# A change to a kernel

A Trainium2 kernel in Tile. Each change is traced through the code before it is run; then its result is given, and at the end why.

## The inputs

From the reference program:

~~~python
D_MODEL = 1024
BATCH = 1
SEQ = 1024
DEPTH = 1
N_META = 16
CHUNK = 128
META_PAD = CHUNK - N_META
RET_HEADS = 4
RET_DK = 128
RET_DV = 256
ATT_HEADS = 8
ATT_GROUPS = 2
ATT_HD = 128
WINDOW = 128
ROPE_THETA = 10000.0
EPS = 1e-6
NEG_INF = -1e30
RET_QK = RET_HEADS * RET_DK
RET_V = RET_HEADS * RET_DV
ATT_Q = ATT_HEADS * ATT_HD
ATT_KV = ATT_GROUPS * ATT_HD
IN_SPLIT = (RET_QK, RET_QK, RET_V, RET_V, ATT_Q, ATT_KV, ATT_KV, ATT_Q, D_MODEL, D_MODEL)
D_IN = 2 * RET_QK + 2 * RET_V + 2 * ATT_Q + 2 * ATT_KV + 2 * D_MODEL
kernel_name = "hybrid_retention_swa_encoder_block"
_drawn_inputs = setup_inputs
def setup_inputs(seed: int = 0) -> dict:
    key = jax.random.key(seed)
    ks = jax.random.split(key, 12)
    f32 = jnp.float32
    nrm = jax.random.normal
    base_decay = jnp.log(2.0 ** (5.0 + jnp.arange(RET_HEADS, dtype=f32)) - 1.0)
    return {
        "x": nrm(ks[0], (BATCH, SEQ, D_MODEL), f32),
        "meta_tokens": nrm(ks[1], (N_META, D_MODEL), f32),
        "pre_norm_w": 1.0 + 0.02 * nrm(ks[2], (DEPTH, D_MODEL), f32),
        "w_in": nrm(ks[3], (DEPTH, D_MODEL, D_IN), f32) * D_MODEL ** -0.5,
        "ret_decay_fwd": base_decay[None] + 0.1 * nrm(ks[4], (DEPTH, RET_HEADS), f32),
        "ret_decay_bwd": base_decay[None] + 0.1 * nrm(ks[5], (DEPTH, RET_HEADS), f32),
        "ret_norm_w": 1.0 + 0.02 * nrm(ks[6], (DEPTH, RET_V), f32),
        "w_ret_branch": nrm(ks[7], (DEPTH, RET_V, D_MODEL), f32) * RET_V ** -0.5,
        "attn_sink": 0.5 * nrm(ks[8], (DEPTH, ATT_HEADS), f32),
        "w_attn_branch": nrm(ks[9], (DEPTH, ATT_Q, D_MODEL), f32) * ATT_Q ** -0.5,
        "w_out": nrm(ks[10], (DEPTH, D_MODEL, D_MODEL), f32) * D_MODEL ** -0.5,
        "post_norm_w": 1.0 + 0.02 * nrm(ks[11], (DEPTH, D_MODEL), f32),
    }
def setup_inputs(seed=0):
    import zlib
    import numpy as np
    out = dict(_drawn_inputs(seed))
    spreads = {}
    factors = {}
    for name, (base, spread) in spreads.items():
        noise = np.random.default_rng([zlib.crc32(name.encode()), seed]).standard_normal(out[name].shape)
        drawn = base * np.exp(spread * noise) if base else spread * noise
        out[name] = __import__('jax').numpy.asarray(drawn.astype(out[name].dtype))
    for name, factor in factors.items():
        out[name] = (out[name] * factor).astype(out[name].dtype)
    return out
~~~

## The kernel

This version passes the check below. Parts that the changes do not touch are left out, as marked.

~~~python
from contextlib import ExitStack
import concourse.bass as bass
import concourse.tile as tile
from concourse import mybir
from concourse._compat import with_exitstack
F32 = mybir.dt.float32
R = mybir.dt.float32r
AF = mybir.ActivationFunctionType
ALU = mybir.AluOpType
D = 1024
SEQ = 1024
NM = 16
T = NM + SEQ
P = 128
KT = D // P
NB = SEQ // P
NH = 4
EPS = 1e-6
SCALE = 128 ** -0.5
# ... lines 20 to 25 stand in the diff
U_AK, U_AV, U_AQ, U_AG = 12, 13, 14, 18
U_GR, U_GA = 22, 26
def cols(c):
    return (0, NM) if c == 0 else (NM + P * (c - 1), NM + P * c)
@with_exitstack
def block_kernel(ctx: ExitStack, tc: tile.TileContext, x0, xT, x, meta, w_in, w_rb, w_ab, w_out, post_w,
                 rope, tab, out):
    nc = tc.nc
    PSUM = bass.MemoryType.PSUM
    keep = ctx.enter_context(tc.tile_pool(name="keep", bufs=1))
    edge = ctx.enter_context(tc.tile_pool(name="edge", bufs=1, side="right"))
    w_stack = ExitStack()
    wp = w_stack.enter_context(tc.tile_pool(name="wp", bufs=1, side="right"))
# ... lines 39 to 44 left out
    oTr_d = dram.tile([KT, P, SEQ], F32, tag="oTr", name="oTr_d")
    oTa_d = dram.tile([KT, P, SEQ], F32, tag="oTa", name="oTa_d")
    rows_d = dram.tile([T], F32, tag="rows", name="rows_d")
    mx_d = dram.tile([KT, P, SEQ], F32, tag="mx", name="mx_d")
    tg_d = dram.tile([2 * KT, P, SEQ], F32, tag="tg", name="tg_d")
    e_d = {(u, p): dram.tile([P, 512], F32, tag=f"e{u}{p}", name=f"e{u}_{p}") for u in PRE for p in PRE[u]}
    xs_d = [dram.tile([4, P, 2, 512], F32, tag=f"xs{i}", name=f"xs{i}") for i in range(2)]
    pre_d = {n: [dram.tile([P, 4, 512], F32, tag=f"pre{n}{s}", name=f"pre{n}{s}") for s in range(2)]
             for n in ("T1", "T2", "T3", "T4")}
# ... lines 54 to 60 left out
    def follow(*ins):
        st = ExitStack()
        for i in ins:
            st.enter_context(tc.issue_after(i))
        return st
    def pool_hi(o, i):
        return nc.gpsimd.tensor_scalar(o, i, 1.0, 1.0, op0=ALU.mult, op1=ALU.mult).ins
    def dve_lo(o, i, hi):
        return nc.vector.tensor_tensor(o, i, hi.bitcast(F32), ALU.subtract).ins
    vec = keep.tile([P, 2 * KT], F32, name="vec")
    nsink = edge.tile([P, 24], F32, name="nsink")[:, 0:8]
    dtab = keep.tile([P, 28], F32, name="dtab")
# ... lines 73 to 79 stand in the diff
        for s, t in enumerate(raw):
            asked[:] = [nc.sync.dma_start(t, src[u, :, 4 * s:4 * s + 4, :]).ins]
        return raw
    asked = []
    def halves_w(u):
        hi, lo = [], []
        def split(t, act):
            h, l = (wp.tile([P, 4, 256], R, tag=f"w{x}", bufs=4, name=f"w{x}{u}_{len(hi)}") for x in "hl")
            if act:
                nc.scalar.copy(h, t)
            else:
                pool_hi(h, t)
            hi.append(h)
            lo.append(l)
            return dve_lo(l, t, h)
        return split, ((lambda k, a, b: hi[k // 4][:, k % 4, a:b]), (lambda k, a, b: lo[k // 4][:, k % 4, a:b]))
    def load_w(src, u, act=False):
        split, w = halves_w(u)
# ... lines 98 to 106 stand in the diff
        for k in range(KT):
            mm3(t[:, 0:b - a], wh(k, m0, m0 + P), wl(k, m0, m0 + P), xh[k][:, a:b], xl[k][:, a:b],
                k == 0, k == KT - 1, True)
# ... lines 110 to 121 stand in the diff
        a, b = cols(c)
        t = pj(name)
        if c == 0:
            for k in range(KT):
                nc.tensor.matmul(t[0:48, 0:256], xm[:, k, 0:48], wh(k, 0, 256), start=k == 0, stop=False,
                                 skip_group_check=True)
                nc.tensor.matmul(t[0:NM, 0:256], xm[:, k, 0:NM], wl(k, 0, 256), start=False, stop=k == KT - 1,
                                 skip_group_check=True)
            nc.scalar.copy(mt, t[32:32 + NM, 0:256])
            nc.vector.tensor_tensor(mt, t[0:NM, 0:256], mt, ALU.add)
            return mt
        for k in range(KT):
            mm3(t[0:b - a, 0:256], xh[k][:, a:b], xl[k][:, a:b], wh(k, 0, 256), wl(k, 0, 256), k == 0, k == KT - 1)
        return t
    ra_stack = ExitStack()
    ra = ra_stack.enter_context(tc.tile_pool(name="ra", bufs=1, reuse_waits="tile"))
    ident = ra.tile([P, P], F32, name="ident")
    cr = ra.tile([P, T], F32, name="cr")
    sr = ra.tile([P, T], F32, name="sr")
    def rope_late(t, a, b, o, nm):
        n = b - a
        m = ra.tile([P, 512], F32, tag="m", bufs=4, name=f"m_{nm}")
        nc.vector.tensor_tensor(m[:, 0:n], t[:, 0:n], sr[:, a:b], ALU.mult)
        nc.vector.tensor_tensor(o[:, 0:n], t[:, 0:n], cr[:, a:b], ALU.mult)
        for r in (0, 64):
            nc.gpsimd.dma_start(o[64 - r:128 - r, 0:n], m[r:r + 64, 0:n], accum_op=ALU.add)
    def rope_evac(t, a, b, o, nm):
        n = b - a
        m1, m2 = (ra.tile([P, 512], F32, tag="m", bufs=4, name=f"m{i}_{nm}") for i in (1, 2))
        nc.vector.tensor_tensor(m1[:, 0:n], t[:, 0:n], cr[:, a:b], ALU.mult)
        nc.vector.tensor_tensor(m2[64:128, 0:n], t[0:64, 0:n], sr[0:64, a:b], ALU.mult)
        rot = nc.vector.tensor_tensor(m2[0:64, 0:n], t[64:128, 0:n], sr[64:128, a:b], ALU.mult).ins
# ... lines 154 to 161 stand in the diff
    ecst, ex = (ra.tile([P, 28], F32, name=n) for n in ("ecst", "ex"))
    sumsq, ms, r2 = (ra.tile([P, 9], F32, name=n) for n in ("sumsq", "ms", "r2"))
    qd = ra.tile([P, 2 * NH, NB], F32, name="qd")
    kdr = ra.tile([P, 2 * NH, 9], F32, name="kdr")
    nc.vector.memset(warm, 0.0)
    def exponentials(dect):
        v = nc.vector
        v.memset(ecst, 2.718281828459045)
# ... lines 170 to 172 left out
    def decays():
        v = nc.vector
        v.tensor_scalar(e2, e, 2.0, None, op0=ALU.add)
# ... lines 176 to 179 left out
    def decay_series(js):
        for j in js:
            t = nc.vector.scalar_tensor_tensor(acc, acc, 1.0 / j, ss, op0=ALU.add, op1=ALU.mult)
        return t.ins
    def decay_exponents(idx):
        v = nc.vector
        v.scalar_tensor_tensor(acc, acc, 1.0, s_, op0=ALU.add, op1=ALU.mult)
        v.scalar_tensor_tensor(lg, acc, -2.0, lg, op0=ALU.mult, op1=ALU.add)
# ... lines 188 to 194 left out
    def decay_table(hs):
        for h in hs:
            t = ra.tile([P, P], F32, tag="rw", bufs=3, name=f"dd{h}")
            nc.vector.tensor_scalar(t, tabt[:, 2 * P:3 * P], lg[:, 4 + h:5 + h], None, op0=ALU.mult)
            nc.vector.scalar_tensor_tensor(t, tabt[:, P:2 * P], lg[:, h:h + 1], t, op0=ALU.mult, op1=ALU.add)
            nc.scalar.activation(DT[:, h], t, AF.Exp)
    qk = {}
    def evac_qk0(*pieces):
        if 0 not in qk:
            qk[0] = [], ra.tile([P, 4, 272], F32, tag="kp", bufs=2, name="kr0")
        q, kt = qk[0]
        for i in pieces:
# ... lines 207 to 209 left out
            else:
                o = ra.tile([P, 512], F32, tag="q", bufs=6, name=f"qr0_{i}")
                q.append(o)
            rot = rope_evac(t, a, b, o, f"qk0_{i}")
        return rot
    with tc.tile_pool(name="setup", bufs=1, reuse_waits="tile") as st:
        head = st.tile([P, 40 + T], F32, name="head")
        dect, idx = head[:, 16:24], head[:, 24:29]
        xr = [head[:, 40:]] + [st.tile([P, T], F32, tag="xr", bufs=KT - 1, name=f"xr{k}") for k in range(1, KT)]
        wt = [], []
        raws = []
        for i in range(2):
            raws.append(keep.tile([P, 4, 256], F32, tag="wr", bufs=2, name=f"wr0_{i}"))
            for j, lst in enumerate(wt):
                lst.append(wp.tile([P, 4, 256], R, tag="wl" if j else "wh", bufs=4, name=f"w0_{i}_{j}"))
# ... lines 225 to 236 left out
        nc.sync.dma_start(head[:, 568:], x0[:, 568:])
        w0_part(1, 2)()
        nc.sync.dma_start(xr[1], xT[1])
        third = w0_part(2, 4)
        nc.sync.dma_start(xr[2], xT[2])
        nc.sync.dma_start(xr[3], xT[3])
        fifth = w0_part(4, 8)
        for k in range(4, KT):
# ... lines 245 to 256 stand in the diff
            for m0, a, b, o in outs:
                mm3(o[:, 0:b - a], w0[0](k, m0, m0 + P), w0[1](k, m0, m0 + P), xh[k][:, a:b], xl[k][:, a:b],
                    k == 0, k == KT - 1)
        between = {1: lambda: third(), 2: decays, 3: lambda: fifth(), 4: lambda: decay_series((15, 13, 11, 9)),
                   5: lambda: decay_series((7, 5, 3)), 6: lambda: decay_exponents(idx)}
        done = None
        for k in range(KT):
            t = xr[k]
            parts = [(0, 528), (528, T)] if k == 0 else [(0, T)]
            nw = vec[:, k:k + 1] if k else head[:, 0:1]
            for a, b in parts:
                high = nc.scalar.activation(xh[k][:, a:b], t[:, a:b], AF.Copy, scale=nw).ins
                with tc.issue_after(done) if done is not None and k > 2 else ExitStack():
                    low = nc.vector.scalar_tensor_tensor(xl[k][:, a:b], t[:, a:b], nw,
                                                         xh[k][:, a:b].bitcast(F32), op0=ALU.mult,
                                                         op1=ALU.subtract).ins
                if k + a == 0:
                    with follow(low):
                        nc.vector.tensor_copy(vec, head[:, 0:2 * KT])
# ... lines 276 to 284 left out
        with follow(low):
            nc.vector.tensor_scalar(nsink, head[:, 29:37], -1.0, None, op0=ALU.mult)
            nc.vector.tensor_copy(rnw, vec[:, KT:2 * KT])
            done = pack_meta()
        split, wv0 = halves_w(U_V)
        raw = fetch_w(w_in, U_V)
        with follow(done):
            for t in raw:
                done = split(t, True)
        for c in range(9):
            a, b = cols(c)
            t = st.tile([P, D if c < 7 else T], F32, tag="xn" if c < 7 else "xr", bufs=7 if c < 7 else KT - 1,
                        name=f"xn{c}")[:, 0:D]
            with follow(asked[0]):
                nc.sync.dma_start(t[0:b - a], meta if c == 0 else x[a - NM:b - NM])
# ... lines 300 to 305 left out
        vmeta0 = ra.tile([P, 272], F32, tag="ak", bufs=2, name="vmeta0")[0:NM, 0:256]
        first = [projT(wv0, 0, "pv0_0", vmeta0), projT(wv0, 1, "pv0_1"), projT(wv0, 2, "pv0_2")]
    with tc.issue_after(rotated):
        turned = evac_qk0(4)
    with tc.issue_after(turned):
        nc.vector.memset(ms, 1.0)
        nc.vector.tensor_scalar(ms[0:NM, 0:1], sumsq[0:NM, 0:1], 1.0 / D, EPS, op0=ALU.mult, op1=ALU.add)
        nc.vector.tensor_scalar(ms[:, 1:9], sumsq[:, 1:9], 1.0 / D, EPS, op0=ALU.mult, op1=ALU.add)
        nc.vector.reciprocal(r2, ms)
        nc.vector.tensor_scalar(r2, r2, SCALE, None, op0=ALU.mult)
        nc.vector.tensor_tensor(kdr[:, :, 1:9], r2[:, 1:9].unsqueeze(1).to_broadcast([P, 2 * NH, NB]),
                                dtab[:, 0:8].unsqueeze(2).to_broadcast([P, 2 * NH, NB]), ALU.mult)
# ... lines 318 to 324 stand in the diff
        nc.sync.dma_start(rbc, rows_d.partition_broadcast(P))
    def turn_factors(a, b):
        for t in (cr, sr):
            nc.vector.tensor_tensor(t[:, a:b], t[:, a:b], rbc[:, a:b], ALU.mult)
    def kd_(i, c, n):
        return kdr[0:n, i, c:c + 1]
    def qdf(h, c):
        return qd[:, h, c - 1:c]
    def qdb(h, c):
        return qd[:, NH + h, c - 1:c]
# ... lines 335 to 340 left out
    vah = va.tile([P, NB, 256], R, name="vah")
    vm = va.tile([P, 256], R, name="vm")
    vmt = va.tile([NM, 256], F32, name="vmt")
    r_stack = ExitStack()
    rp = r_stack.enter_context(tc.tile_pool(name="rp", bufs=1, reuse_waits="tile"))
    def gen_qk(h):
        w = load_w(w_in, U_QK + h)
        q, kt = [], ra.tile([P, 4, 272], F32, tag="kp", bufs=2, name=f"kr{h}")
# ... lines 349 to 353 left out
        for i, (a, b) in enumerate(HALVES):
            t = yield from proj(w, 0, a, b, f"pq{h}_{i}")
            o = ra.tile([P, 512], F32, tag="q", bufs=6, name=f"qr{h}_{i}")
            rope_late(t, a, b, o, f"q{h}_{i}")
            q.append(o)
            yield
    pend = []
    def retention(h, fill, begin=lambda: None):
# ... lines 362 to 364 left out
        if h == NH - 1:
            wak.append(load_w(w_in, U_AK, True))
        vmeta = rp.tile([NM, 256], F32, tag="vmeta", bufs=2, name=f"vmeta{h}")
# ... lines 368 to 372 left out
        def ksl(c):
            if c == 0:
                return kt[:, 0, 0:NM]
            i = (c - 1) // 2
            o = P * ((c - 1) % 2) + (NM if i == 0 else 0)
            return kt[:, i, o:o + P]
        def stage1(c):
            n = NM if c == 0 else P
            pv = first.pop(0) if first else projT(wv, c, f"pv{h}_{c}", vmeta)
            vh = rp.tile([P, 256], R, tag="vh", bufs=4, name=f"vh{h}_{c}")
            vl = rp.tile([P, 256], R, tag="vl", bufs=4, name=f"vl{h}_{c}")
# ... lines 384 to 390 left out
            for d in ("f", "b"):
                if d == "f" and c > 7 or d == "b" and c < 2:
                    continue
                sc = kd_(h, c, n) if d == "f" else kd_(NH + h, c, n)
                a = rp.tile([P, P], R, tag="kh" + d, bufs=2, name=f"kh{d}{h}_{c}")
                b = rp.tile([P, P], R, tag="kl" + d, bufs=2, name=f"kl{d}{h}_{c}")
# ... lines 397 to 401 left out
            if c > 0:
                sd = rp.tile([P, P], F32, tag="sd", bufs=3, name=f"sd{h}_{c}")
                a = rp.tile([P, P], R, tag="sh", bufs=3, name=f"sh{h}_{c}")
                b = rp.tile([P, P], R, tag="sl", bufs=3, name=f"sl{h}_{c}")
# ... lines 406 to 410 left out
        def split_state(sr_, nm):
            a = rp.tile([P, 256], R, tag="Sh", bufs=2, name=f"Sh{nm}")
            b = rp.tile([P, 256], R, tag="Sl", bufs=2, name=f"Sl{nm}")
            state["S"] = pool_hi(a, sr_)
            dve_lo(b, sr_, a)
            return a, b
        def stage2(c):
            n, vh, vl, kd, s = st1.pop(c)
            if c > 0:
# ... lines 420 to 425 left out
                nc.vector.scalar_tensor_tensor(o, pa[:, 256:512], qdf(h, c), o, op0=ALU.mult, op1=ALU.add)
            if kd:
                pk = p2(f"pkv{h}_{c}")
            if "f" in kd:
                a, b = kd["f"]
                mm3(pk[:, 0:256], a[0:n], b[0:n], vh[0:n], vl[0:n], True, True)
                new = rp.tile([P, 256], F32, tag="S", bufs=2, name=f"Sf{h}_{c}")
                if c == 0:
                    nc.vector.tensor_copy(new, pk[:, 0:256])
                else:
                    nc.vector.scalar_tensor_tensor(new, state["f"], cdf(h), pk[:, 0:256], op0=ALU.mult, op1=ALU.add)
# ... lines 437 to 447 left out
        for i in range(2):
            qh.append(rp.tile([P, 512], R, tag="qh", bufs=2, name=f"qh{h}_{i}"))
            ql.append(rp.tile([P, 512], R, tag="ql", bufs=2, name=f"ql{h}_{i}"))
            pool_hi(qh[i], q[i])
            dve_lo(ql[i], q[i], qh[i])
        for c in range(9):
            if 0 < c < 8:
                stage1(c + 1)
            if c == 1:
                while pend:
                    pend.pop(0)()
            if h == 0 and c == 4:
                pins.extend((state["v"], state["vl"], state["S"]))
            if h == NH - 1 and c == 1:
                pre_fetch(6)
            if h == NH - 1 and c == 2:
                with tc.issue_after(state["vl"]):
                    pre_sums(6)
            if h == NH - 1 and c in (4, 6):
                fill(KT)
            if h == NH - 1 and 1 < c < 6:
                with tc.issue_after(state["vl"]):
                    turn_factors(*PIECES[c - 2])
# ... lines 471 to 476 stand in the diff
        ost = [None]
        def finish(c):
            o = op[c - 1]
            to = p1(f"to{h}_{c}")
            for e_ in range(2):
                latest[:] = [nc.tensor.transpose(to[:, P * e_:P * e_ + P], o[:, P * e_:P * e_ + P], ident).ins]
            if c % 2 == 0:
                ost[0] = rp.tile([P, 2, 256], F32, tag="ost", bufs=2, name=f"ost{h}_{c}")
            w0 = P * ((c - 1) % 2)
            for e_ in range(2):
                nc.scalar.activation(ost[0][:, e_, w0:w0 + P], to[:, P * e_:P * e_ + P], AF.Copy,
                                     scale=rnw[:, 2 * h + e_:2 * h + e_ + 1])
# ... lines 489 to 491 left out
        for c in range(NB, 0, -1):
            o = op[c - 1]
            if c > 1:
                nxt = kvb[c - 1]
                if c < NB:
                    nxt = rp.tile([P, 256], F32, tag="S", bufs=2, name=f"Sb{h}_{c}")
                    nc.vector.scalar_tensor_tensor(nxt, state["b"], cdb(h), kvb[c - 1], op0=ALU.mult, op1=ALU.add)
                state["b"] = nxt
                state["bs", c - 1] = split_state(nxt, f"b{h}_{c}")
            if c < NB:
# ... lines 502 to 504 left out
                nc.vector.scalar_tensor_tensor(o, pb[:, 0:256], qdb(h, c), o, op0=ALU.mult, op1=ALU.add)
# ... lines 506 to 510 left out
            near = nc.vector.tensor_scalar(rs, mv[:, 1:2], EPS, None, op0=ALU.add).ins
            nc.gpsimd.tensor_tensor(rs, rs, mhalf[:, 0:1], ALU.pow)
# ... lines 513 to 517 left out
            if c < 8:
                with ExitStack() as behind:
                    for p in pins:
                        behind.enter_context(tc.issue_after(p))
                    fill(KT)
# ... lines 523 to 541 left out
    def split_q(hp, e_, i):
        o = aq[hp][e_, i]
        h, l = (aw.tile([P, 512], R, tag=f"aq{t}", bufs=4, name=f"aq{t}{hp}_{i}{e_}") for t in "hl")
        nc.scalar.copy(h, o)
        dve_lo(l, o, h)
        aqs[hp, e_, i] = h, l
    def fetch_aq(hp):
        raw = fetch_w(w_in, U_AQ + hp)
        split, wq[hp] = halves_w(U_AQ + hp)
        begun["q", hp] = lambda s: split(raw[s], True)
    def fetch_ak():
        raw = fetch_w(w_in, U_AK)
        split, w_ = halves_w(U_AK)
        wak.append(w_)
        begun["k", 1] = lambda s: split(raw[s], True)
# ... lines 557 to 559 left out
    def gen_aq(hp, i, es=(0, 1)):
# ... lines 561 to 565 left out
        for e_ in es:
            t = yield from proj(wq[hp], P * e_, a, b, f"paq{hp}_{i}{e_}")
            o = ra.tile([P, 512], F32, tag="q", bufs=6, name=f"aq{hp}_{i}{e_}")
            rope_late(t, a, b, o, f"aq{hp}_{i}{e_}")
            aq[hp][e_, i] = o
# ... lines 571 to 574 left out
    def keys(g, i):
        if not i:
            kT[g] = [ra.tile([P, 4, 272], R, tag="kp", bufs=2, name=f"kT{s}{g}") for s in "hl"]
        kh, kl = kT[g]
        o = rotated_k.pop((g, i))
        s = NM if i == 0 else 0
        nc.scalar.copy(kh[:, i, 0:256], o[:, s:s + 256])
        dve_lo(kl[:, i, 0:256], o[:, s:s + 256], kh[:, i, 0:256])
        if i == 0:
            for j in range(4):
                nc.scalar.copy(kh[:, j, 256:272], o[:, 0:NM])
                dve_lo(kl[:, j, 256:272], o[:, 0:NM], kh[:, j, 256:272])
    def gen_ak(g, pieces_=range(4)):
        if not wak:
            wak.append(load_w(w_in, U_AK))
        for i in pieces_:
            a, b = PIECES[i]
            t = yield from proj(wak[0], P * g, a, b, f"pak{g}_{i}")
            o = rotated_k[g, i] = ra.tile([P, 272], F32, tag="ak", bufs=2, name=f"akr{g}_{i}")
# ... lines 594 to 601 left out
    SUMS = ("T1", (0, 0), (0, 1), (0, 0)), ("T3", (0, 1), (1, 1), (0, 1)), ("T2", (1, 1), (1, 1), (0, 0)), (
        "T4", (1, 0), (1, 0), (1, 1))
    def sum_fetch(q):
        k, c = q // 2, slice(256 * (q % 2), 256 * (q % 2) + 256)
        for i in range(2):
            xsum[i] = t = ap.tile([P, 2, 256], F32, tag="xs", bufs=2, name=f"xs{i}{q}")
            nc.sync.dma_start(t, xT[4 * i + k, :, NM:T].rearrange("p (j t) -> p j t", j=2)[:, :, c])
# ... lines 609 to 614 left out
        for _, o, a, b in SUMS[2 * part:2 * part + 2]:
# ... lines 616 to 620 left out
    def pre_load(k, src):
        w[k] = {}
        for i, j in ((0, 0), (0, 1), (1, 1), (1, 0)):
            w[k][i, j] = t = stage(f"w{i}{j}{k}", 1)
            src(t, 4 * i + k, j)
    def pre_split(k, behind):
        x = w.pop(k)
        for n, o, a, b in SUMS:
            with tc.issue_after(behind):
                nc.vector.tensor_tensor(x[o], x[a], x[b], ALU.subtract)
            h, l = (stage(f"w{n}{k}{e_}", s, R) for s, e_ in enumerate("hl"))
# ... lines 632 to 637 left out
    def pre_fetch(u):
        n = P * len(PRE[u])
        raw = [keep.tile([P, 4, 256], F32, tag="wr", bufs=2, name=f"we{u}_{j}") for j in range(len(PRE[u]))]
        for j, t in enumerate(reversed(raw)):
            nc.sync.dma_start(t[:, :, 0:n], w_in[gates[u], :, 4 - 4 * j:8 - 4 * j, 0:n])
        fetched_w[u] = raw
    def pre_sums(u, only=range(3)):
        raw, n = fetched_w[u], P * len(PRE[u])
        t = raw[-1]
        if n > P:
            v = t[:, :, P:n]
            for i in only:
                a, b, op = ((raw[0][:, :, P:n], v, ALU.add), (v, raw[0][:, :, 0:P], ALU.subtract),
# ... lines 651 to 654 left out
    def pre_parts(u):
        t, n = fetched_w.pop(u)[-1], P * len(PRE[u])
        h = wp.tile([P, 4, 256], R, tag="wh", bufs=4, name=f"weh{u}")[:, :, 0:n]
        l = wp.tile([P, 4, 256], R, tag="wl", bufs=4, name=f"wel{u}")[:, :, 0:n]
# ... lines 659 to 661 left out
    def gen_pre(u):
# ... lines 663 to 667 left out
        h, l = parts.pop(u)
        for p in PRE[u]:
            b = pj(f"pe{u}_{p}")
            m = slice(P * (p - 2), P * (p - 1))
            c = slice(NM + 512 * (p - 2), NM + 512 * (p - 1))
            for k in range(4):
                mm3(b, h[:, k, m], l[:, k, m], xh[4 + k][:, c], xl[4 + k][:, c], k == 0, k == 3, True)
                if k < 3:
                    yield
            o = ra.tile([P, 512], F32, tag="m", bufs=4, name=f"e{u}_{p}")
# ... lines 678 to 690 left out
        for _ in range(n):
# ... lines 692 to 704 left out
    def begin_head(h):
# ... lines 706 to 708 left out
        drains.append(drain)
        heads.append(retention(h, fill, (lambda: begin_head(h + 1)) if h < 3 else lambda: None))
        next(heads[h])
    with tc.issue_after(normed):
        nc.vector.tensor_tensor(qd, rcol[:, 1:9].unsqueeze(1).to_broadcast([P, 2 * NH, NB]),
                                dtab[:, 8:16].unsqueeze(2).to_broadcast([P, 2 * NH, NB]), ALU.mult)
    with tc.issue_after(rotated):
        begin_head(0)
        for h in range(NH):
            next(heads[h], None)
            drains[h]()
    val = [ra.tile([P, 512], R, tag="q", bufs=6, name=f"val{b}") for b in range(NB // 2)]
# ... lines 721 to 723 left out
    def gen_av():
        w = load_w(w_in, U_AV)
        for c in range(9):
            mt = None if c else vmt
            t = projT(w, c, f"pav{c}", mt)
            if c == 0:
                nc.scalar.activation(mt, mt, AF.Copy, scale=rcol[0:NM, 0:1])
                for r in range(4):
                    nc.vector.tensor_copy(vm[32 * r:32 * r + NM], mt)
                dve_lo(mt.bitcast(R), mt, vm[0:NM])
                for r in range(2):
                    nc.sync.dma_start(vm[32 * r + NM:32 * r + 2 * NM].bitcast(F32), mt)
# ... lines 736 to 741 left out
    av = gen_av()
    next(av)
    with follow(last["pb"]):
        next(av)
    with follow(*latest):
        while pend:
            pend.pop(0)()
    with follow(*latest):
# ... lines 750 to 760 stand in the diff
    def stage(name, j=0, dt=F32):
        return (yp if j else lp).tile([P, 512], dt, tag=f"sg{int(j)}", bufs=8 if j else 7, name=name)
    def gtile(name):
        return gp.tile([P, 512], F32, tag="g", bufs=6, name=name)
    def split_b(n, k, src):
        h, l = B[n]
        nc.scalar.copy(h[:, k], src)
        dve_lo(l[:, k], src, h[:, k])
    class Phase:
        def __init__(self, nm, seq, load, post, fetch=None, apart=(), early=(), pre={}):
            self.nm, self.load, self.post, self.fetch, self.pre = nm, load, post, fetch, pre
            self.seq = [(u, p) for u, p in seq if p not in pre.get(u, ())]
            self.apart, self.early = apart, early
            self.raw, self.s, self.ops, self.u, self.e = {}, {}, {}, {}, {}
            self.cur = None
        def block(self, u, n):
            i, j = int(n[1]) - 1, int(n[2]) - 1
            if (u, j) not in self.raw:
                self.load(self.raw_tile(u, j), u, j)
            return self.raw[u, j][:, :, P * i:P * i + P]
        def raw_tile(self, u, j):
            t = (lp if u % 2 else keep).tile([P, 4, 256], F32, tag="wr", bufs=2, name=f"wr{self.nm}{u}_{j}")
            self.raw[u, j] = t
# ... lines 784 to 792 stand in the diff
            self.cur = u // 2
            g = nc.vector.tensor_tensor
            made = {1: 2, 6: 3}.get(p)
            if made not in self.pre.get(u, ()):
                made = None
            for q in (p, made):
                if self.fetch and q in POST and u not in self.early:
                    self.fetch(u, *POST[q])
            if made:
                self.e[u, made] = gtile(f"e{u}{made}")
                nc.sync.dma_start(self.e[u, made], e_d[u, made])
# ... lines 804 to 829 stand in the diff
        def product(self, u, p):
            if (self.nm, u, p) == final:
                return self.last_product(u, p)
            st = self.u.setdefault(u, {})
            at = {1: "X", 6: "X", 7: "W" if u in self.apart else "X", 5: "Y", 3: "V" if u in self.early or (self.nm, u) == final[:2] else "Y", 2: "Z",
                  4: "W" if u in self.apart else "X"}[p]
            new = at not in st
            if new:
                b = free.pop(0)
                st[at] = bank(b, f"b{self.nm}{u}_{p}"), b
            t = st[at][0]
            h, l = self.ops.pop((u, p))
            bh, bl = B[PROD[p][1]]
            for k in range(4):
                mm3(t, h[:, k], l[:, k], bh[:, k], bl[:, k], new and k == 0, k == 3, True)
            self.combine(u, p, st)
        def last_product(self, u, p):
            h, l = self.ops.pop((u, p))
            bh, bl = B[PROD[p][1]]
            o = self.u[u]["u3"]
            for a in (0, 256):
                t = bank(free.pop(0), f"b{self.nm}{u}_{p}_{a}")
# ... lines 852 to 854 left out
                with tc.high_priority(200):
                    nc.vector.tensor_tensor(o[:, s], o[:, s], t[:, 0:256], ALU.add)
                    o_tail(o, a)
        def combine(self, u, p, st):
            def new(tag):
                return (lp if tag == "c1" else yp).tile([P, 512], F32, tag=tag, bufs=2, name=f"{tag}{self.nm}{u}")
            def copy(tag):
                st[tag] = new(tag)
                nc.scalar.copy(st[tag], st["X"][0])
            def plus(o, i, at):
                near[:] = [nc.vector.tensor_tensor(o, i, st[at][0], add).ins]
                return o
            def done(at):
                free.append(st[at][1])
            apart, early = u in self.apart, u in self.early
            if p == 1:
                copy("c1")
                e = self.e.pop((u, 2), None)
                if e is not None:
                    nc.vector.tensor_tensor(st["c1"], st["c1"], e, add)
                    self.post(u, 0, 0, st["c1"])
            elif p == 6 and (u, 3) in self.e:
                st["u2"] = new("u2")
                plus(st["u2"], self.e.pop((u, 3)), "X")
                self.post(u, 0, 1, plus(st["u2"], st["u2"], "Y"))
            elif p == 2:
                self.post(u, 0, 0, plus(st["c1"], st["c1"], "Z"))
                done("Z")
            elif p == 6:
                copy("u2")
                if (self.nm, u) == final[:2]:
                    plus(st["u2"], st["u2"], "Y")
                if apart:
                    done("X")
                    st["u3"] = plus(new("u3"), st["u2"], "W")
                if early:
                    plus(st["u2"], st["u2"], "V")
                    done("V")
                    self.post(u, 0, 1, plus(st["u2"], st["u2"], "Y"))
            elif p == 7 and not apart:
                copy("u3")
                if (self.nm, u) == final[:2]:
                    done("X")
            elif p == 3 and (self.nm, u) == final[:2]:
                self.post(u, 0, 1, plus(st["u2"], st["u2"], "V"))
                done("V")
            elif p == 3 and not early:
                self.post(u, 0, 1, plus(new("c5") if apart else st["u2"], st["u2"], "Y"))
                done("Y")
            elif p == 4 and apart:
                self.post(u, 1, 0, plus(st["u2"], st["u2"], "W"))
                done("W")
            elif p == 4:
                self.post(u, 1, 0, st["X"][0], new("c5"))
                done("X")
            if "u3" in st and "Y" in st and "c22" not in st:
                st["c22"] = plus(new("c5") if (self.nm, u) == final[:2] else st["u3"], st["u3"], "Y")
                self.post(u, 1, 1, st["c22"])
                if early or 3 in self.pre.get(u, ()) or (self.nm, u) == final[:2]:
# ... lines 914 to 916 left out
    def sequence(n, first=ORDER):
# ... lines 918 to 920 left out
        return [(u + e_, p) for u in range(0, n, 2) for p in (ORDER if u else first) for e_ in range(2)]
    def get_pre(n):
        for s in range(2):
            nc.sync.dma_start(B[n][s].bitcast(F32), pre_d[n][s])
# ... lines 925 to 930 left out
    def refill(nm, src):
        x = {}
        def load(i, j):
            def f():
                for k in range(4):
                    x[i, j, k] = t = stage(f"{nm}{i}{j}{k}", j)
                    src(t, 4 * i + k, j)
            return f
        def minus(o, a, b):
            nc.vector.tensor_tensor(x[*o], x[*a], x[*b], sub)
# ... lines 941 to 945 left out
        def t1():
            for k in range(4):
                minus((0, 0, k), (0, 1, k), (0, 0, k))
                split_b("T1", k, x[0, 0, k])
# ... lines 950 to 956 left out
        def b21():
            for k in range(4):
                split_b("B21", k, x[1, 0, k])
# ... lines 960 to 962 left out
        if nm == "a":
            return {-16: [load(0, 0)], -14: [load(1, 1)], -13: [plain("B11", 0, 0)], -11: [got("T1")],
                    -10: [load(1, 0)], -9: [got("T2")], -7: [plain("B21", 1, 0)], -5: [got("T3")],
                    -3: [plain("B22", 1, 1)], -1: [got("T4")]}
        return {-16: [load(0, 0), load(0, 1)], -14: [load(1, 1)], -13: [plain("B11", 0, 0)], -11: [t1],
                -10: [load(1, 0)], -9: [t2, t3], -7: [b21], -5: [plain("T3", 0, 1)], -3: [plain("B22", 1, 1)],
                -1: [plain("T4", 0, 0)]}
    def run(phases):
        jobs = [(ph, u, p) for ph, _ in phases for u, p in ph.seq]
        hooks, i = {}, 0
        for ph, src in phases:
            i += len(ph.seq)
            if src:
                hooks.update({i + j: f for j, f in refill(ph.nm, src).items()})
        for u in (0, 1):
            hooks.setdefault(len(jobs) - len(ph_o.seq) - 11 + u, []).insert(0, lambda u=u: ph_o.block(u, "A11"))
# ... lines 979 to 991 left out
    def w_loader(src, u0=None):
        def load(t, u, j):
            nc.sync.dma_start(t, src[u0[u] if u0 else u, :, 4 * j:4 * j + 4, :])
        return load
    def act_src(d):
        def src(o, k, j):
            nc.sync.dma_start(o, d[k, :, 512 * j:512 * j + 512])
        return src
# ... lines 1000 to 1006 left out
    def z_post(u, i, j, o, to=None):
        s = slice(512 * j, 512 * j + 512)
        to = o if to is None else to
        nc.vector.tensor_tensor(to, o, rbc[:, half[j]], mul)
        while late:
            late.pop()()
# ... lines 1013 to 1018 left out
        v, d = fetched.pop((u, i, j))
# ... lines 1020 to 1023 left out
        late.append(gated)
    def kept(br, u, j):
        return br and j and u > 1
    def y_fetch(br):
        def fetch(u, i, j):
            s = slice(512 * j, 512 * j + 512)
            g = gtile(f"tg{br}_{u}{i}{j}")
            nc.sync.dma_start(g, tg_d[KT * br + 2 * u + i, :, s])
# ... lines 1032 to 1037 left out
    def y_post(br):
        def post(u, i, j, o, to=None):
            s = slice(512 * j, 512 * j + 512)
            to = o if to is None else to
            g, m = fetched.pop((br, u, i, j))
            nc.vector.scalar_tensor_tensor(to, g, 1.0, o, op0=ALU.add, op1=ALU.mult)
            d = mx_d[2 * u + i, :, s]
            if m is not None:
                for b in range(2):
                    if (b, 1) not in ph_o.raw:
                        ph_o.raw_tile(b, 1)
                    v = slice(256 * b, 256 * b + 256)
                    nc.vector.tensor_tensor(ph_o.raw[b, 1][:, 2 * (u - 2) + i, :], to[:, v], m[:, v], ALU.add)
            elif br:
                nc.gpsimd.dma_start(d, to, accum_op=ALU.add)
# ... lines 1053 to 1062 left out
    def o_post(u, i, j, o, to=None):
# ... lines 1064 to 1067 left out
        if r not in rows:
            rows[r] = (gp.tile([P, 3], F32, tag="ms2", bufs=4, name=f"ms2_{r}"), [], [])
            if u == 3:
                xres[i] = (lp if i else keep).tile([P, 4, 256], F32, tag="wr", bufs=2, name=f"xres{i}")
                xres[i] = xres[i].rearrange("p a b -> p (a b)")
                nc.sync.dma_start(xres[i], x[P * r:P * r + P])
        m2, parts, _ = rows[r]
        square(r, m2, j, o)
        to = o if to is None else to
# ... lines 1077 to 1080 left out
        parts.append((s, to, o))
        if len(parts) == 2:
            o_out(r)
    def square(r, m2, c, o):
        m1 = rows[r][2]
        jk = gtile(f"jk{r}_{c}")
        nc.scalar.activation(jk[:, 0:o.shape[1]], o, AF.Square, accum_out=m2[:, c:c + 1])
        if not m1:
            m1.append(gp.tile([P, 1], F32, tag="ms1", bufs=4, name=f"ms1_{r}"))
            nc.vector.tensor_scalar(m1[0], m2[:, c:c + 1], 0.25 / D, EPS, op0=ALU.mult, op1=ALU.add)
        else:
            nc.vector.scalar_tensor_tensor(m1[0], m2[:, c:c + 1], 0.25 / D, m1[0], op0=ALU.mult, op1=ALU.add)
    def o_out(r):
        m2, parts, (m1,) = rows[r]
        nc.gpsimd.tensor_tensor(m1, m1, mhalf[:, 0:1], ALU.pow)
        for s, to, o in parts:
            if r in (2, 3):
                nc.vector.scalar_tensor_tensor(to, to, m1, o[:, s], op0=ALU.mult, op1=ALU.add)
# ... lines 1099 to 1101 left out
            nc.gpsimd.dma_start(out[P * r:P * r + P, s], to, accum_op=ALU.add)
    def o_tail(o, a):
        m2, parts, _ = rows[3]
# ... lines 1105 to 1107 left out
        if a:
# ... lines 1109 to 1111 left out
            parts.append((slice(0, 512), o, xres[1]))
# ... lines 1113 to 1124 left out
    aw = w_stack.enter_context(tc.tile_pool(name="aw", bufs=1, reuse_waits="tile", side="right"))
    ap = a_stack.enter_context(tc.tile_pool(name="ap", bufs=1, reuse_waits="tile"))
    pm = [ap.tile([P, 256], R, name=f"pm{i}") for i in range(2)]
    for t in pm:
        nc.vector.memset(t.bitcast(F32), 0.0)
    def attention():
        oa = [None]
        raw = [aw.tile([P, 401], F32, tag=f"raw{e_}", bufs=1, name=f"raw{e_}") for e_ in range(2)]
        st1, st2 = {}, {}
        def stage1(hp, n):
            g = hp // 2
            kh, kl = (t.rearrange("p a b -> p (a b)") for t in kT[g])
            if n == 0:
                start, wid, mo, blocks, moff = 0, 272, 144, [(0, 0), (1, 128)], 256
            else:
                start = 272 * ((n - 1) // 2) + 128 * ((n - 1) % 2)
                mo = 0
                wid = 272 if n == 7 else 400
# ... lines 1143 to 1149 left out
            nm_ = ap.tile([P, 2], F32, tag="nm", bufs=3, name=f"nm{hp}_{n}")
# ... lines 1151 to 1153 left out
            for e_ in range(2):
                hd = 2 * hp + e_
                if (hp, e_, i) not in aqs:
                    split_q(hp, e_, i)
                a_, b_ = (t[:, o0:o0 + P] for t in aqs[hp, e_, i])
                s = p2(f"ps{hd}_{n}")
                mm3(s[:, 0:wid], a_, b_, kh[:, start:start + wid], kl[:, start:start + wid], True, True)
                if n == 0:
                    if hp:
# ... lines 1163 to 1169 stand in the diff
                pt.append(p[:, 1:401])
            last["sum"] = nc.vector.reciprocal(den, den).ins
            softmax.append(last["sum"])
            for e_ in range(2):
                if hp == 3 and n > 5:
                    softmax.append(nc.scalar.activation(pt[e_][:, 0:wid], pt[e_][:, 0:wid], AF.Copy,
                                                        scale=den[:, e_:e_ + 1]).ins)
                    continue
                nc.gpsimd.tensor_scalar(pt[e_][:, 0:wid], pt[e_][:, 0:wid], den[:, e_:e_ + 1], 1.0, op0=ALU.mult,
                                        op1=ALU.mult)
            both = ap.tile([P, 2, 2, NM], F32, tag="pm2", bufs=2, name=f"pm2_{hp}_{n}")
            w_ = pp[:, :, 1 + moff:1 + moff + NM].unsqueeze(2).to_broadcast([P, 2, 2, NM])
            if hp == 3 and n > 5:
                softmax.append(nc.scalar.copy(both, w_).ins)
# ... lines 1184 to 1186 left out
        def stage2(hp, n):
            pt, blocks, both = st1.pop((hp, n))
            t1 = p1(f"pt1_{hp}_{n}")
            for j in range(2):
                for e_ in range(2):
                    o = blocks[j][1]
                    nc.tensor.transpose(t1[:, 256 * j + P * e_:256 * j + P * e_ + P], pt[e_][:, o:o + P], ident)
            t2 = p1(f"pt2_{hp}_{n}")
            if len(blocks) > 2:
                for e_ in range(2):
                    o = blocks[2][1]
                    nc.tensor.transpose(t2[:, 256 + P * e_:256 + P * e_ + P], pt[e_][:, o:o + P], ident)
            latest[:] = [nc.tensor.transpose(t2[0:4 * NM, 0:P], both, ident).ins]
            ah = ap.tile([P, 512], R, tag="pah", bufs=2, name=f"pah{hp}_{n}")
            al = ap.tile([P, 512], R, tag="pal", bufs=2, name=f"pal{hp}_{n}")
            m = pm[n % 2]
            nc.scalar.copy(ah, t1)
            heads = [(slice(32 * e_, 32 * e_ + 32), slice(P * e_, P * e_ + P)) for e_ in range(2)]
# ... lines 1205 to 1207 left out
            for j in range(2):
                bl.append((blocks[j][0], ah[:, 256 * j:256 * j + 256], al[:, 256 * j:256 * j + 256]))
            if len(blocks) > 2:
                bh_ = ap.tile([P, 256], R, tag="pbh", bufs=2, name=f"pbh{hp}_{n}")
                bl_ = ap.tile([P, 256], R, tag="pbl", bufs=2, name=f"pbl{hp}_{n}")
                last["hi"] = nc.scalar.copy(bh_, t2[:, 256:512]).ins
                bl.append((blocks[2][0], bh_, bl_))
# ... lines 1215 to 1220 left out
        def stage3(hp, n):
            g = hp // 2
            bl, m = st2.pop((hp, n))
# ... lines 1224 to 1304 left out
    lp = ctx.enter_context(tc.tile_pool(name="lp", bufs=1, reuse_waits="tile", side="right"))
# ... lines 1306 to 1310 left out
    get_sum("T1")
    next(i)
    next(steps)
    for _ in i:
# ... lines 1315 to 1319 left out
    yp, gp, yt = (ctx.enter_context(tc.tile_pool(name=n, bufs=1, reuse_waits="tile")) for n in ("yp", "gp", "yt"))
    for n in ("T2", "T3", "T4"):
        B[n] = [yt.tile([P, 4, 512], R, name=f"{n}{s}")[:, :, :] for s in range(2)]
# ... lines 1323 to 1325 left out
    for _ in steps:
        pass
def _constants():
    import numpy as np
    f = np.float32
    half = 64
    inv = (f(10000.0) ** (-np.arange(half, dtype=f) * f(2.0) / f(128.0))).astype(f)
    pos = np.arange(T, dtype=f)
    ang = pos[:, None] * inv[None, :]
    c, s = np.cos(ang).T.astype(f), np.sin(ang).T.astype(f)
# ... lines 1336 to 1339 left out
    z = np.zeros((P, 144))
    rel = j[None, :] - j[:, None]
    idx = np.stack([127 - j, j, j + 1, 128 - j, np.maximum(15 - j, 0)], 1)
    tab = np.concatenate([prev, z, nxt, z[:, :16], np.eye(P), np.maximum(rel, 0), np.maximum(-rel, 0)], 1)
    return np.ascontiguousarray(rope), np.ascontiguousarray(tab.astype(f)), idx.astype(f)
def arrange(inputs):
# ... lines 1346 to 1348 left out
    def units(w, order):
        n = w.shape[1]
        w = w.reshape(KT, P, n // P, P)[:, :, order]
        return con(w.reshape(KT, P, n // 256, 256).transpose(2, 1, 0, 3))
# ... lines 1353 to 1357 left out
    rope, tab, idx = _constants()
    xT = con(np.concatenate([meta, x], 0).T.reshape(KT, P, T))
    dec = np.concatenate([i["ret_decay_fwd"][0], i["ret_decay_bwd"][0]])
    small = [i["pre_norm_w"][0].reshape(KT, P).T, i["ret_norm_w"][0].reshape(KT, P).T, np.tile(dec, (P, 1)), idx,
# ... lines 1362 to 1376 left out
_OUT = ((SEQ, D), "float32")
def kernel(**inputs):
# ... lines 1379 to 1383 left out
    for name, a in arrange(inputs).items():
        arrays[f"in_{name}_dram"] = a
        args.append(nc.dram_tensor(f"in_{name}_dram", a.shape, mybir.dt.from_np(a.dtype), kind="ExternalInput").ap())
    args.append(nc.dram_tensor("out_0_dram", _OUT[0], mybir.dt.from_np(np.dtype(_OUT[1])), kind="ExternalOutput").ap())
# ... lines 1388 to 1391 left out
~~~

## The check

Each version is built for the chip and then run in the instruction-level simulator with its race detector on. The run must end, and the outputs must be finite and agree with the reference within bounds. A version can fail by a data race, a semaphore race, a deadlock, NaN or inf, wrong values, a read of memory that it has not written, or a refusal by the build. The simulator fills memory that was never written with NaN and refuses most reads of bytes that still belong to an earlier tile. Tile gives a tile its slot at its first write; tiles of one tag take their slots in the order in which the code first writes them, while other ready work may be reordered; a deadlock over slots is found when the kernel is built. The race detector takes semaphore waits and drains, with what follows from them, as order. Queue order serves between TensorE's matmuls and transposes, except in the row-tile case below; on another engine it does not order a compute instruction's write after an earlier compute instruction's read, whatever the distance. It also counts as data races, when nothing orders them, two engines on one PSUM bank and 32-partition quadrant, reads included; two matmuls from different row tiles of one tiling mode into one bank and quadrant; and two Pool instructions in which different Q7 cores both read or both write the same 16 partitions, the cores being counted from each operand's start partition. A wait on an engine's compute instruction covers its earlier compute instructions. Most reads of SBUF or PSUM bytes last written under another tensor's name are refused, padding included.

## Change 1, to the kernel above

~~~diff
--- before.py
+++ after.py
@@ -20,6 +20,7 @@
 PIECES = [(0, 272), (272, 528), (528, 784), (784, 1040)]
 HALVES = [(16, 528), (528, 1040)]
 MW = 416
+LEFT = 48
 FILL = (9, 9, 7, 7, 7, 7, 6, 6), (7,) * 8, (7, 6, 6, 6, 6, 6, 6, 5), (5, 5, 5, 5, 5, 5, 8)
 PRE = {u: (2, 3) if u > 5 else (2,) for u in range(2, 14)}
 U_QK, U_V, U_G = 0, 4, 8
@@ -73,7 +74,7 @@
     rcol = keep.tile([P, 9], F32, name="rcol")
     rbc = keep.tile([P, T], F32, name="rbc")
     rnw = keep.tile([P, KT], F32, name="rnw")
-    mhalf = keep.tile([P, 24], F32, name="mhalf")
+    mhalf = keep.tile([P, 40], F32, name="mhalf")
     nc.vector.memset(mhalf, -0.5)
     def fetch_w(src, u):
         raw = [keep.tile([P, 4, 256], F32, tag="wr", bufs=2, name=f"wr{u}_{s}") for s in range(2)]
@@ -98,9 +99,8 @@
         for t in fetch_w(src, u):
             split(t, act)
         return w
-    big = [[keep.tile([P, 4, T], R, name=f"big{i}_{s}") for i in range(2)] for s in range(2)]
-    xh = [big[0][k // 4][:, k % 4] for k in range(KT)]
-    xl = [big[1][k // 4][:, k % 4] for k in range(KT)]
+    big = [keep.tile([P, KT, LEFT + T], R, name=f"big{s}") for s in range(2)]
+    xh, xl = ([b[:, k, LEFT:LEFT + T] for k in range(KT)] for b in big)
     def proj(w, m0, a, b, name):
         wh, wl = w
         t = pj(name)
@@ -110,12 +110,13 @@
             if k < KT - 1:
                 yield
         return t
-    xm = wp.tile([P, KT, 2 * 32], R, name="xm")
+    xm = wp.tile([P, KT, 32 + NM], R, name="xm")
     nc.vector.memset(xm.bitcast(F32), 0.0)
     def pack_meta():
         for i in range(2):
             for s in range(2):
-                t = nc.vector.tensor_copy(xm[:, 4 * i:4 * i + 4, 32 * s:32 * s + NM], big[s][i][:, :, 0:NM].bitcast(F32))
+                t = nc.vector.tensor_copy(xm[:, 4 * i:4 * i + 4, 32 * s:32 * s + NM],
+                                          big[s][:, 4 * i:4 * i + 4, LEFT:LEFT + NM].bitcast(F32))
         return t.ins
     def projT(w, c, name, mt=None):
         wh, wl = w
@@ -154,8 +155,7 @@
         nc.gpsimd.tensor_tensor(o[:, 0:n], m1[:, 0:n], m2[:, 0:n], ALU.add)
         return rot
     DT = ra.tile([P, NH, P], F32, name="DT")
-    tabt = ra.tile([P, 3 * P], F32, name="tabt")
-    mask = ra.tile([P, MW], F32, name="mask")
+    tabt = ra.tile([P, MW], F32, tag="tb", bufs=1, name="tabt")
     warm = ra.tile([P, 1], F32, name="warm")
     neg, na, e, e2, s_, ss, acc, lg = (ra.tile([P, 8], F32, name=n) for n in (
         "neg", "na", "e", "e2", "s_", "ss", "acc", "lg"))
@@ -245,12 +245,12 @@
             nc.sync.dma_start(xr[k], xT[k])
         nc.sync.dma_start(cr, rope[0])
         nc.sync.dma_start(sr, rope[1])
-        nc.sync.dma_start(tabt, tab[:, MW:])
+        nc.sync.dma_start(tabt[:, 0:3 * P], tab[:, MW:])
         w0 = tuple((lambda k, a, b, l=l: l[k // 4][:, k % 4, a:b]) for l in wt)
         idle = pj("idle")
         zeros = xm.rearrange("p k e -> p (k e)")
         for i in range(8):
-            nc.tensor.matmul(idle, zeros[:, 0:P], zeros, start=True, stop=True)
+            nc.tensor.matmul(idle[:, 0:KT * (32 + NM)], zeros[:, 0:P], zeros, start=True, stop=True)
         outs = [(P, a, b, t(f"pk0_{a}")) for (a, b), t in zip(PIECES, (pj, pj, p1, p3))]
         outs = [(0, a, b, p2(f"pq0_{a}")) for a, b in HALVES] + outs
         def qk0_mm(k):
@@ -318,7 +318,10 @@
         normed = nc.vector.tensor_tensor(kdr[:, 0:NH, 0], r2[:, 0:1].to_broadcast([P, NH]), dtab[:, 16:20], ALU.mult).ins
     nc.gpsimd.tensor_tensor(rcol, ms, mhalf[:, 0:9], ALU.pow)
     nc.vector.tensor_copy(ident, tabt[:, 0:P])
-    nc.sync.dma_start(mask, tab[:, 0:MW])
+    mask = []
+    def load_mask():
+        mask.append(tabt)
+        nc.sync.dma_start(mask[0], tab[:, 0:MW])
     def row_factors():
         nc.sync.dma_start(rows_d[0:NM].unsqueeze(1), rcol[0:NM, 0:1])
         nc.sync.dma_start(rows_d[NM:T].rearrange("(c p) -> p c", p=P), rcol[:, 1:9])
@@ -471,6 +474,8 @@
             if h < NH - 1 and c == 4:
                 with tc.issue_after(state["vl"]):
                     decay_table((h + 1,))
+                if h == NH - 2:
+                    load_mask()
             if h == 1 and c == 2:
                 row_factors()
             stage2(c)
@@ -750,11 +755,14 @@
         next(av, None)
     r_stack.close()
     half = [slice(NM, NM + 512), slice(NM + 512, T)]
-    B = {"B11": [big[s][0][:, :, half[0]] for s in range(2)], "T1": [big[s][0][:, :, half[1]] for s in range(2)],
-         "B21": [big[s][1][:, :, half[0]] for s in range(2)], "B22": [big[s][1][:, :, half[1]] for s in range(2)]}
+    B = {n: [big[s][:, 4 * i:4 * i + 4, LEFT + half[j].start:LEFT + half[j].stop] for s in range(2)]
+         for n, i, j in (("B11", 0, 0), ("T1", 0, 1), ("B21", 1, 0), ("B22", 1, 1))}
     PROD = {1: ("A11", "B11"), 2: ("A12", "B21"), 3: ("S4", "B22"), 4: ("A22", "T4"), 5: ("S1", "T1"),
             6: ("S2", "T2"), 7: ("S3", "T3")}
     free = ["pj"] * 3
+    def by_halves(t):
+        return t.rearrange("p k (a c) -> p k a c", a=2)
+    sum_bufs = [b[:, :, 0:LEFT + NM].bitcast(F32).rearrange("p (k a) c -> p k a c", a=2) for b in big] + [None]
     POST = {2: (0, 0), 7: (1, 1), 3: (0, 1), 4: (1, 0)}
     final = "o", 3, 4
     sub, mul, add = ALU.subtract, ALU.mult, ALU.add
@@ -784,9 +792,17 @@
             return t
         def split(self, u, p, src):
             h, l = (lp.tile([P, 4, P], R, tag=t, bufs=LEAD, name=f"{t}{self.nm}{u}_{p}") for t in ("lh", "ll"))
+            self.ops[u, p] = h, l
+            if len(src.shape) > 3:
+                h, l = by_halves(h), by_halves(l)
             nc.scalar.copy(h, src)
             dve_lo(l, src, h)
-            self.ops[u, p] = h, l
+        def sums(self, u, n):
+            b = sum_bufs.pop(0)
+            sum_bufs.append(b)
+            if b is None:
+                return by_halves(lp.tile([P, 4, P], F32, tag="st", bufs=1, name=f"st{self.nm}{u}{n}"))
+            return b
         def prepare(self, u, p):
             if self.cur is not None and u // 2 != self.cur:
                 self.raw = {}
@@ -804,26 +820,26 @@
             if p in (1, 2, 4):
                 self.split(u, p, self.block(u, PROD[p][0]))
             elif p == 7:
-                t = lp.tile([P, 4, P], F32, tag="st", bufs=3, name=f"st{self.nm}{u}S3")
-                g(t, self.block(u, "A11"), self.block(u, "A21"), sub)
+                t = self.sums(u, "S3")
+                g(t, by_halves(self.block(u, "A11")), by_halves(self.block(u, "A21")), sub)
                 self.split(u, 7, t)
             elif p == 5:
-                t = self.s[u] = lp.tile([P, 4, P], F32, tag="st", bufs=3, name=f"st{self.nm}{u}S")
-                g(t, self.block(u, "A21"), self.block(u, "A22"), add)
+                t = self.s[u] = self.sums(u, "S")
+                g(t, by_halves(self.block(u, "A21")), by_halves(self.block(u, "A22")), add)
                 self.split(u, 5, t)
-                g(t, t, self.block(u, "A11"), sub)
+                g(t, t, by_halves(self.block(u, "A11")), sub)
             elif p == 6:
                 t = self.s[u]
                 self.split(u, 6, t)
                 if u in self.early or 3 in self.pre.get(u, ()):
                     del self.s[u]
                 else:
-                    g(t, self.block(u, "A12"), t, sub)
+                    g(t, by_halves(self.block(u, "A12")), t, sub)
             elif u in self.early:
-                t = lp.tile([P, 4, P], F32, tag="st", bufs=3, name=f"st{self.nm}{u}S4")
-                g(t, self.block(u, "A21"), self.block(u, "A22"), add)
-                g(t, t, self.block(u, "A11"), sub)
-                g(t, self.block(u, "A12"), t, sub)
+                t = self.sums(u, "S4")
+                g(t, by_halves(self.block(u, "A21")), by_halves(self.block(u, "A22")), add)
+                g(t, t, by_halves(self.block(u, "A11")), sub)
+                g(t, by_halves(self.block(u, "A12")), t, sub)
                 self.split(u, 3, t)
             else:
                 self.split(u, 3, self.s.pop(u))
@@ -1163,7 +1179,7 @@
                         raw[e_] = aw.tile([P, 401], F32, tag=f"raw{e_}", bufs=1, name=f"raw{hd}")
                     nc.vector.tensor_copy(raw[e_][:, 0:1], nsink[:, hd:hd + 1])
                 p = pp[:, e_]
-                nc.vector.tensor_tensor_reduce(raw[e_][:, 1:1 + wid], s[:, 0:wid], mask[:, mo:mo + wid], -SCALE,
+                nc.vector.tensor_tensor_reduce(raw[e_][:, 1:1 + wid], s[:, 0:wid], mask[0][:, mo:mo + wid], -SCALE,
                                                nsink[:, hd:hd + 1], ALU.add, ALU.min, nm_[:, e_:e_ + 1])
                 last["exp"] = nc.scalar.activation(p[:, 0:1 + wid], raw[e_][:, 0:1 + wid], AF.Exp, scale=-1.0,
                                                    bias=nm_[:, e_:e_ + 1], accum_out=den[:, e_:e_ + 1]).ins
~~~

### Trace

1. The diff, hunk by hunk.
   - `LEFT = 48` is a new constant.
   - `mhalf` goes from 24 to 40 columns.
   - Four `big` tiles `[P, 4, T]` become two `[P, KT, LEFT + T]`; `xh` and `xl` are views from column 48.
   - `xm` shrinks from 64 to 48 columns per k, and `pack_meta` reads the new views.
   - `tabt` becomes `[P, MW]` with tag "tb"; the separate `mask` tile goes.
   - The setup DMA writes `tabt[:, 0:3 * P]`; the idle matmuls use 384 columns.
   - `load_mask` refills `tabt`, called in `retention` at h = 2, c = 4.
   - `B` is re-sliced; `by_halves` and `sum_bufs` appear.
   - `split` and `prepare` use 4-D views; `sums` replaces three "st" slots by two views of `big` plus one "st" slot.
   - Attention reads `mask[0]`.

2. `xm` indices. `pack_meta` writes `32 * s:32 * s + NM`, so 0:16 and 32:48. The matmuls read `xm[:, k, 0:48]` and `xm[:, k, 0:NM]`, inside 48 columns. Columns 16:32 come from the memset. The idle rhs is 8 * 48 = 384 columns and the output is `idle[:, 0:384]`, under the 512 fp32 of a bank. This holds.

3. `big` indices. Token t is at column 48 + t, the row is 48 + 1040 = 1088. `B11` takes 64:576 and `T1` takes 576:1088, with i choosing k 0..3 or 4..7. These are the old tokens 16:528 and 528:1040. `pack_meta` takes 48:64, tokens 0..15. All agree with the old layout.

4. Does the mask reload destroy a table still needed? The columns of `tab` after 416 are eye, rel and -rel, 384 in all, so the first DMA fits. Readers are the `ident` copy and `decay_table`. Inside `h < NH - 1 and c == 4`, h = 2 traces `decay_table((3,))`, the last table, and only then `load_mask()`. The DMA therefore comes after every printed table reader in program order, and Tile's tracked write-after-read edge makes it wait. It writes all 416 columns, and `mask[0]` is read only in attention, traced later. The list is non-empty by then. Closed.

5. Space. `big` grows from 4 * 4 * 1040 * 4 = 66560 to 2 * 8 * 1088 * 4 = 69632 bytes, +3072. `mhalf` adds 64. `ra` loses 1536 (1536 + 1664 down to 1664), `xm` loses 512, and "st" loses 4096 in `lp`. With `ra` and `wp` open the net is about +1088; in the phases with `lp` it falls by at least 960 against `keep`'s growth. The totals cannot be formed, since several pool contents are left out.

6. Operands of `sums`. `b[:, :, 0:64]` is `[P, 8, 64]`; `"p (k a) c -> p k a c"` gives `[P, 4, 2, 64]` with steps 2176, 1088, 1. `by_halves` of `[P, 4, 128]` gives the same shape. The partition stays in dim 0, and three free dims remain. Element (k, a, c) matches column 64a + c on both sides, so `split` copies corresponding elements. The left 48 columns have no earlier writer, but `g(t, ...)` writes all 64 columns before `split` reads them.

7. Are the meta columns 48:64 still wanted when `sums` overwrites them? The printed `projT` takes c = 0 from `xm`; `gen_pre` starts at NM; `B` starts at 64. Key projections of piece 0 read them, but they precede the attention that consumes the keys, and `next(steps)` stands late. Tile orders the overlap. No fault appears in the printed lines.

8. Is the rotation of three buffers equivalent to three slots? `sums` does `b = sum_bufs.pop(0)` then `sum_bufs.append(b)`, a strict round robin: big0, big1, st, big0, ... The old tag drew from a pool of free slots, where a short-lived tile returns its slot at its release. So lifetimes must be traced.

9. Lifetimes need `ORDER`, whose line is left out, but printed lines constrain it. `p == 6` reads `self.s[u]`, made at p = 5, so 5 precedes 6. For a unit not in `apart`, products 1, 6, 7 accumulate in "X"; `copy("u2")` at 6 must see 1 + 6, and `copy("u3")` at 7 must see 1 + 6 + 7, so 6 precedes 7. `c22` is u3 plus Y taken before product 3 adds into Y, so 7 precedes 3. The refill offsets agree: B11 at -13, T1 at -11, T2 at -9, B21 at -7, T3 at -5, B22 at -3, T4 at -1 give the order 1, 5, 6, 2, 7, 3, 4, two jobs each.

10. `sequence` emits `for p in ... for e_ in range(2)`, so both units of a pair alternate. Run it for u = 2, 3 with the rotation at big0:
   - 5 for u = 2: S2 in big0.
   - 5 for u = 3: S3rd unit's sum in big1.
   - 6 for both: `g(t, by_halves(self.block(u, "A12")), t, sub)` leaves S4 in big0 and big1, kept in `self.s`.
   - 7 for u = 2: its difference goes to st.
   - 7 for u = 3: the pop gives big0, and `A11 - A21` of unit 3 is written there.
   - 3 for u = 2: `self.split(u, 3, self.s.pop(u))` reads big0, still believed to hold unit 2's S4.

   With another starting offset the first and fourth of four consecutive calls still share a buffer, since 4 = 1 + 3.

11. Does something skip this? `early` units make S4 afresh, but they need product 3 in "V" before 6, which `ORDER` does not give; the separate `first` order applies only to u = 0. `PRE` drops product 3 only for its own gate units above 5, so u = 2..5 there keep it, and the `w_rb`, `w_ab` and `w_out` products have no printed precomputation. At least a pair such as u = 2, 3 follows step 10.

12. Would Tile catch it? The rewritten view is the same tile, not a new one, so no slot is requested and no release is awaited. Tile orders the write after p = 6's reads and p = 3's read after the write. There is no race, the bytes are finite and under the same tensor name. In the old code the first S3 tile, short-lived, gave its slot to the second while both S tiles stayed live; that is why three slots sufficed.

13. Effect. Product 3 of the first unit of the pair becomes (A11 - A21 of the other unit) times B22 in place of S4 times B22, entering `c12` at full magnitude through `plus(..., "Y")`. Half of a 128-row block of the output products is unrelated data.

14. Weighing. The mask reload, `xm` and `big` re-slicing close. Space is unproved but nearly balanced. The round robin overwriting a live sum is certain on every schedule, since it sits in program order. The forecast is a run that ends with finite but wrong outputs.

Verdict before the run: it gives wrong values (chance of passing: 10 in 100).

### Result

The version deadlocked.

~~~text
DeadlockException: Deadlock detected!
Tile a110_11186 (needed by I-11187, InstDMACopy from kernel.py::1014) is waiting for a slot of tag 'sg1' of pool 'yp' (bufs=8); all of that tag's slots are held by r010_10443, r011_10445, r012_10447, r013_10449, r110_10491, r111_10493, r112_10495, r113_10497.
Tile wra1_0_10755 (needed by I-10756, InstDMACopy from kernel.py::1010) is waiting for a slot of tag 'wr' of pool 'lp' (bufs=2); all of that tag's slots are held by wrr3_0_10367, wrr3_1_10412.
Tile str3S3_10581 (needed by I-10582, InstTensorTensor from kernel.py::824) is waiting for a slot of tag 'st' of pool 'lp' (bufs=1); all of that tag's slots are held by str2S_10388.
Tile wra0_1_10776 (needed by I-10777, InstDMACopy from kernel.py::1010) is waiting for a slot of tag 'wr' of pool 'keep' (bufs=2); all of that tag's slots are held by wra0_0_10724, wrr2_1_10389.
Tile a003_11144 (needed by I-11145, InstDMACopy from kernel.py::1014) is waiting for a slot of tag 'sg0' of pool 'lp' (bufs=7); all of that tag's slots are held by a000_11138, a001_11140, a002_11142, r000_10435, r001_10437, r002_10439, r003_10441.
Tile tg1_100_10899 (needed by I-10900, InstDMACopy from kernel.py::1047) is waiting for a slot of tag 'g' of pool 'gp' (bufs=6); all of that tag's slots are held by tg0_201_10609, tg0_210_10667, tg0_301_10645, tg0_310_10701, tg0_311_10579, tg1_000_10878.
If the tiles on a line above must be live at the same time, raise bufs= for their tag or give some of them another tag.
  line 1404, in kernel: with tile.TileContext(nc, schedule_with_timeline_sim=True) as tc:
~~~

## Why change 1 failed

Another version passed the same check. Against the failing version:

~~~diff
--- before.py
+++ after.py
@@ -320,7 +320,7 @@
     nc.vector.tensor_copy(ident, tabt[:, 0:P])
     mask = []
     def load_mask():
-        mask.append(tabt)
+        mask.append(ra.tile([P, MW], F32, tag="tb", bufs=1, name="mask"))
         nc.sync.dma_start(mask[0], tab[:, 0:MW])
     def row_factors():
         nc.sync.dma_start(rows_d[0:NM].unsqueeze(1), rcol[0:NM, 0:1])
@@ -762,12 +762,12 @@
     free = ["pj"] * 3
     def by_halves(t):
         return t.rearrange("p k (a c) -> p k a c", a=2)
-    sum_bufs = [b[:, :, 0:LEFT + NM].bitcast(F32).rearrange("p (k a) c -> p k a c", a=2) for b in big] + [None]
+    sum_bufs = [None]
     POST = {2: (0, 0), 7: (1, 1), 3: (0, 1), 4: (1, 0)}
     final = "o", 3, 4
     sub, mul, add = ALU.subtract, ALU.mult, ALU.add
     def stage(name, j=0, dt=F32):
-        return (yp if j else lp).tile([P, 512], dt, tag=f"sg{int(j)}", bufs=8 if j else 7, name=name)
+        return (yp if j else lp).tile([P, 512], dt, tag=f"sg{int(j)}", bufs=8 if j else 5, name=name)
     def gtile(name):
         return gp.tile([P, 512], F32, tag="g", bufs=6, name=name)
     def split_b(n, k, src):
@@ -801,7 +801,7 @@
             b = sum_bufs.pop(0)
             sum_bufs.append(b)
             if b is None:
-                return by_halves(lp.tile([P, 4, P], F32, tag="st", bufs=1, name=f"st{self.nm}{u}{n}"))
+                return by_halves(lp.tile([P, 4, P], F32, tag="st", bufs=3, name=f"st{self.nm}{u}{n}"))
             return b
         def prepare(self, u, p):
             if self.cur is not None and u // 2 != self.cur:
~~~

The deciding line of the message is that `str3S3` waits for tag `st` (`bufs=1`), whose slot `str2S` holds.

`sums` hands out three buffers in strict turn: two views of `big`, then the one `st` tile. The names put unit 2's sum of phase r on `st`. The next calls then fall as unit 3's sum on the first view, unit 2's S3 on the second and unit 3's S3 on `st` again: the first and fourth of four calls meet.

`str2S` is still live. Product 6 stores S4 in it by `g(t, by_halves(self.block(u, "A12")), t, sub)`, and only `self.split(u, 3, self.s.pop(u))` ends its use. That split comes after unit 3's S3 and, likely, its `lh` and `ll` tiles stand behind that product's tiles in tag order, which the check fixes. So neither can go first. The `wr`, `sg0`, `sg1` and `g` lines are likely downstream of this stop.

The repair sets `sum_bufs = [None]` and `bufs=3`, so a short-lived S3 gives its slot to the next one while both sums live. Two more slots cost 2 * 2048 = 4096 bytes per partition, paid by `sg0` going from 7 to 5. This cures the fault. The other hunk, a new `mask` tile in `load_mask`, does not touch the `st` tag. The governing rule, that a tile waits for a free slot of its tag, comes from the message and the check.

On a chip. The build stops while the instructions are being ordered, so no program exists and nothing reaches a chip.

The trace in hindsight. Steps 8 to 10 found the true weakness: four calls per pair over three buffers, with the first and fourth sharing while the first is live.

The slip is in step 10, "with the rotation at big0", and in step 12, "no slot is requested and no release is awaited". Both hold only when the shared buffer is a view of `big`. The trace said another offset shares as well, but never asked what happens when the shared entry is `None`. The printed branch `if b is None:` answers it: a new `st` tile with `bufs=1`, which must wait.

Four calls also move the rotation on by one per ordinary pair, so within three such pairs in a row the first call would reach `st` whatever the start. Step 14's ranking then turns round: the build meets the deadlock before any value is computed. Step 14's "certain on every schedule" is not reached either, since the build completes no schedule. Wrong values from an overwritten view were not run. The passing version has neither fault, since it takes no views and has three `st` slots.

To carry over. When a pool tag's slots are replaced by a fixed rotation that mixes plain views with a smaller tag, follow the rotation across several pairs for each starting position. A live view is overwritten, but a live tile of the tag makes its successor wait, and that can be a deadlock at build.
